# A change to a kernel

A Trainium2 kernel in raw Bass. Each change is traced through the code before it is run; then its result is given, and at the end why.

## The inputs

From the reference program:

~~~python
D_MODEL = 1024
BATCH = 1
SEQ = 512
DEPTH = 2
N_MIXERS = 2
EPS = 1e-6
M_HEADS = 8
M_QK_DIM = D_MODEL // (2 * M_HEADS)
M_V_DIM = D_MODEL // M_HEADS
M_CHUNK = 64
GATE_CAP = 15.0
M_IN = 2 * M_HEADS * M_QK_DIM + M_HEADS * M_V_DIM + D_MODEL + 2 * M_HEADS
A_HEAD_DIM = 64
A_Q_HEADS = D_MODEL // A_HEAD_DIM
A_KV_HEADS = 2
A_GROUP = A_Q_HEADS // A_KV_HEADS
WINDOW = 128
A_BLOCK = 128
A_IN = (A_Q_HEADS + 2 * A_KV_HEADS) * A_HEAD_DIM
D_FF = int(math.ceil(8 * D_MODEL / 3 / 128)) * 128
CONV_W = 3
N_MLSTM_LAYERS = (DEPTH + 1) // 2
N_ATTN_LAYERS = DEPTH // 2
kernel_name = "hybrid_mlstm_swa_sink_convffn"
_drawn_inputs = setup_inputs
def setup_inputs(seed: int = 0) -> dict:
    key = jax.random.key(seed)
    ks = jax.random.split(key, 24)
    nrm = lambda k, shape, s: jax.random.normal(k, shape, jnp.float32) * s
    LM, LA = N_MLSTM_LAYERS, N_ATTN_LAYERS
    f_bias = jnp.broadcast_to(jnp.linspace(3.0, 6.0, M_HEADS), (LM, M_HEADS)) + nrm(ks[2], (LM, M_HEADS), 0.1)
    i_bias = nrm(ks[3], (LM, M_HEADS), 0.1)
    gain = lambda k: 1.0 + nrm(k, (DEPTH, D_MODEL), 0.02)
    return {
        "x": nrm(ks[0], (BATCH, SEQ, D_MODEL), 1.0),
        "m_w_in": nrm(ks[1], (LM, D_MODEL, M_IN), D_MODEL ** -0.5),
        "m_gate_bias": jnp.stack([i_bias, f_bias], axis=1),
        "m_head_norm": 1.0 + nrm(ks[4], (LM, M_HEADS * M_V_DIM), 0.02),
        "m_w_out": nrm(ks[5], (LM, M_HEADS * M_V_DIM, D_MODEL), (M_HEADS * M_V_DIM) ** -0.5),
        "a_w_in": nrm(ks[6], (LA, D_MODEL, A_IN), D_MODEL ** -0.5),
        "a_b_in": nrm(ks[7], (LA, A_IN), 0.02),
        "a_sinks": nrm(ks[8], (LA, A_Q_HEADS), 0.5),
        "a_w_out": nrm(ks[9], (LA, A_Q_HEADS * A_HEAD_DIM, D_MODEL), (A_Q_HEADS * A_HEAD_DIM) ** -0.5),
        "a_b_out": nrm(ks[10], (LA, D_MODEL), 0.02),
        "norm_mix_pre": gain(ks[11]),
        "norm_mix_post": gain(ks[12]),
        "norm_ffn_pre": gain(ks[13]),
        "norm_ffn_post": gain(ks[14]),
        "f_w_up": nrm(ks[15], (DEPTH, D_MODEL, 2 * D_FF), D_MODEL ** -0.5),
        "f_conv_w": nrm(ks[16], (DEPTH, CONV_W, D_FF), CONV_W ** -0.5),
        "f_conv_b": nrm(ks[17], (DEPTH, D_FF), 0.02),
        "f_w_down": nrm(ks[18], (DEPTH, D_FF, D_MODEL), D_FF ** -0.5),
    }
def setup_inputs(seed=0):
    import zlib
    import numpy as np
    out = dict(_drawn_inputs(seed))
    spreads = {}
    factors = {'m_head_norm': 2.68, 'a_sinks': 7.666, 'norm_ffn_post': 3.2, 'f_conv_b': 3.316}
    for name, (base, spread) in spreads.items():
        noise = np.random.default_rng([zlib.crc32(name.encode()), seed]).standard_normal(out[name].shape)
        drawn = base * np.exp(spread * noise) if base else spread * noise
        out[name] = __import__('jax').numpy.asarray(drawn.astype(out[name].dtype))
    for name, factor in factors.items():
        out[name] = (out[name] * factor).astype(out[name].dtype)
    return out
~~~

## The kernel

This version passes the check below. Parts that the changes do not touch are left out, as marked.

~~~python
from contextlib import ExitStack
import concourse.bass as bass
from concourse import mybir
F32 = mybir.dt.float32
F32R = mybir.dt.float32r
BF16 = mybir.dt.bfloat16
ALU = mybir.AluOpType
ACT = mybir.ActivationFunctionType
P = 128
EPS = 1e-6
GATE_CAP = 15.0
MASKED = -1.0e30
# ... lines 13 to 15 left out
def trunk(nc, x, x_turned, columns, m_w_in, m_gate_bias, m_w_out, a_w_in, a_sinks, a_w_out,
          a_b_out, norm_mix_pre, norm_mix_post, norm_ffn_pre, norm_ffn_post, f_w_up, f_w_down, out):
    S, D = x.shape[1], x.shape[2]
    NB = S // P
    KT = D // P
    FF = f_w_down.shape[1]
    FT = FF // P
    MH = m_gate_bias.shape[2]
    DK, DV = D // (2 * MH), D // MH
    DH = 64
    QH = a_sinks.shape[1]
    KVH = (a_w_in.shape[2] // DH - QH) // 2
    HALF = 512
    ROWS = 2 * MH
    NS = 2 * NB
    HG = MH // 2
    AG = 4
    ASTEPS = QH // AG
    assert NB == 4 and KT == 8 and FT == 22 and MH == 8 and DV == P and DK == 64 and KVH == 2
    QK_UNITS, V_UNITS, O_UNITS = 2 * MH * DK // P, MH * DV * D // (P * D), D // P
# ... lines 36 to 38 left out
    G_V = 1 + QK_UNITS
    G_O = G_V + V_UNITS
    G_MOUT = G_O + O_UNITS
# ... lines 42 to 66 left out
        return counted(max(users, default=-1))
    def counted(g):
        return g + 1 + CREDIT
    with ExitStack() as ctx:
        def sb(name, shape, dt=F32):
            return ctx.enter_context(nc.sbuf_tensor(name, shape, dt))
        def sem(name):
            return ctx.enter_context(nc.semaphore(name))
        ps = ctx.enter_context(nc.psum_tensor("ps", [P, 8, HALF], F32))
# ... lines 76 to 83 left out
        arena = sb("arena", [P, 64 * 256 + 40])
        KB = 256
        ident = sb("ident", [P, P])
        causal = sb("causal", [P, P])
        ones = sb("ones", [P, 1])
# ... lines 89 to 94 stand in the diff
        VECS = 2 * 4 * FT + MH + A_UNITS
        vecs = sb("vecs", [P, VECS])
        g_col = sb("g_col", [P, KT])
        rs_col = sb("rs_col", [P, NB])
        u_all = [g[:].rearrange("p (h t) -> p h t", h=MH) for g in (g_post, g_pre)]
# ... lines 100 to 102 left out
        gate_b = sb("gate_b", [P, 2])
        hn_half = sb("hn_half", [P, MH])
        gt = sb("gt", [P, NB, 4, MH])
# ... lines 106 to 112 stand in the diff
        sink = sb("sink", [P, QH])
        asm = sb("asm", [P, 2, 6, AG])
        DV1 = DV + 1
        V = NB * MH * DV1
        v_tok = arena[:, 0:V].rearrange("p (c h v) -> p c h v", c=NB, h=MH)
        o_sig = arena[:, V:V + 16 * KB].rearrange("p (k t) -> p k t", k=KT)
        rows = arena[0:MH, V:V + 16 * KB].rearrange("p (r t) -> p r t", r=8)
        zrow = rows[:, 5]
        Q = V + 16 * KB
        qk_t = arena[:, Q:Q + 16 * KB].rearrange("p (k t) -> p k t", k=QK_UNITS)
        gated = arena[:, Q:Q + 4 * KB].rearrange("p (k t) -> p k t", k=KT)
# ... lines 124 to 133 stand in the diff
        va = arena[:, 20 * KB:22 * KB].rearrange("p (c f) -> p c f", c=NB)
        sc = arena[:, 22 * KB:30 * KB].rearrange("p (b j k) -> p b j k", b=2, j=AG)
        p_t = arena[:, 30 * KB:46 * KB].rearrange("p (b j k) -> p b j k", b=4, j=AG)
        b_out = arena[:, 60 * KB:64 * KB]
        hid = arena[:, 0:44 * KB].rearrange("p (f t) -> p f t", f=FT)
        cv = arena[:, 44 * KB:48 * KB].rearrange("p (b t) -> p b t", b=2)
        tmp = arena[:, 48 * KB:52 * KB]
        zn = arena[:, 52 * KB:60 * KB].rearrange("p (b f) -> p b f", b=2)
# ... lines 142 to 148 stand in the diff
        gate_sum = arena[0:40, Q + 7 * HALF:Q + 8 * HALF]
        hid_pair = [[w[:, 2, j * HALF:(j + 1) * HALF] for w in (w_hi, w_lo)] for j in range(2)]
        raw_in = [sem(f"raw_in{i}") for i in range(4)]
        w_hi_done, w_lo_done, w_used = sem("w_hi_done"), sem("w_lo_done"), sem("w_used")
        x_in = [sem(f"x_in{i}") for i in range(NB)]
        gain_in = sem("gain_in")
        vec_in, const_in, bout_in = sem("vec_in"), sem("const_in"), sem("bout_in")
        xt_in = [sem(f"xt_in{i}") for i in range(1 + KT // 2)]
        g_col_in, w_first_in, wg_in = sem("g_col_in"), sem("w_first_in"), sem("wg_in")
        first_hi, even_hi, even_lo = sem("first_hi"), sem("even_hi"), sem("even_lo")
        x_hi, x_lo, x_sq, sum_done = sem("x_hi"), sem("x_lo"), sem("x_sq"), sem("sum_done")
        ss_mm, rs_done, os_done, oh_mm = sem("ss_mm"), sem("rs_done"), sem("os_done"), sem("oh_mm")
        out_done = sem("out_done")
        half_sq, half_bias, yg_done = sem("half_sq"), sem("half_bias"), sem("yg_done")
        pool_done = sem("pool_done")
        act_chain, dve_chain = sem("act_chain"), sem("dve_chain")
        y_done, rs_post, rs_pre = sem("y_done"), sem("rs_post"), sem("rs_pre")
        yb_done, h_done = sem("yb_done"), sem("h_done")
        zn_done, zt_done, z_hi, z_lo = sem("zn_done"), sem("zt_done"), sem("z_hi"), sem("z_lo")
        cv0, cv1, cv2 = (sem(n) for n in ("cv0", "cv1", "cv2"))
        silu_done, hid_done = sem("silu_done"), sem("hid_done")
# ... lines 170 to 175 stand in the diff
        row_ready = sem("row_ready")
        row_act = sem("row_act")
        e_raw, e_exp, st_mm, w_done, n_mm, num_done, c_done, sq_done = (
            sem(n) for n in ("e_raw", "e_exp", "st_mm", "w_done", "n_mm", "num_done",
                             "c_done", "sq_done"))
        o_tanh, o_done = sem("o_tanh"), sem("o_done")
        fac_dve, fac_act = sem("fac_dve"), sem("fac_act")
        hs_done, ht_mm, gated_done, op_hi, op_lo = (
            sem(n) for n in ("hs_done", "ht_mm", "gated_done", "op_hi", "op_lo"))
        va_mm, va_done, s_mm, mx_done, p_done, pt_mm, pt_done, pv_mm, o_hi, o_lo = (
            sem(n) for n in ("va_mm", "va_done", "s_mm", "mx_done", "p_done", "pt_mm", "pt_done",
                             "pv_mm", "o_hi", "o_lo"))
        pn_done = sem("pn_done")
        qb_mm = sem("qb_mm")
        t_mm, t_hi, t_lo, inv_done = sem("t_mm"), sem("t_hi"), sem("t_lo"), sem("inv_done")
# ... lines 191 to 196 left out
        def products(n):
            last = [G_MOUT + KT, G_DOWN[0] + FT, G_AOUT + KT, G_DOWN[1] + FT][n // NB] - 1
            return (w_used, counted(last)) if n % NB == NB - 1 else (y_done, n - n // NB + 1)
# ... lines 200 to 209 left out
                    ("pre", NB - 1), ("turn", NB - 1, 0), ("turn", NB - 1, 1)]
        AT_STEPS = NB * ASTEPS
        WORK = [[w for w in block_work(s) if w[1] >= 0] for s in range(AT_STEPS + 1)]
# ... lines 213 to 221 stand in the diff
        def a_bank(n):
            return (0, 1, 2, 3, 2, 3, 5, 6, 7, 5)[n]
        def pair(s, j):
# ... lines 225 to 232 left out
        def _(sp):
# ... lines 234 to 237 left out
            def load_free(g):
                last = [q for q in range(g) if SLOT[q] % 4 == SLOT[g] % 4 and DMAS[q]]
                if last:
                    sp.wait_ge(w_lo_done, counted(last[-1]))
            def gains(post, pre):
                if post is not None:
                    nc.sync.dma_start(g_post[:], post.partition_broadcast(P)).then_inc(gain_in, 16)
                if pre is not None:
                    nc.sync.dma_start(g_pre[:], pre.partition_broadcast(P)).then_inc(gain_in, 16)
# ... lines 247 to 260 left out
            sp.wait_ge(pool_done, 1)
# ... lines 262 to 267 left out
            nc.sync.dma_start(sink[:], a_sinks[0].partition_broadcast(P)).then_inc(const_in, 16)
            nc.sync.dma_start(vecs[:], columns[:, KT:]).then_inc(vec_in, 16)
            for n in range(FIRST, QK_UNITS):
                g = g_qk(n)
# ... lines 272 to 279 stand in the diff
                load_free(G_V + n)
                load(G_V + n, w_k[:, 2 * kp:2 * kp + 2, VC + half * HALF:VC + (half + 1) * HALF],
                     raw[:, SLOT[G_V + n] % 4].rearrange("p (k c) -> p k c", k=2))
            OC = VC + MH * DV
            for n in range(O_UNITS):
                load_free(G_O + n)
                load(G_O + n, w_k[:, :, OC + n * P:OC + (n + 1) * P],
                     raw[:, SLOT[G_O + n] % 4].rearrange("p (k c) -> p k c", k=KT))
# ... lines 288 to 297 stand in the diff
                for j in range(4):
                    load_free(up + j)
                    tile = FT * (j % 2) + j // 2
                    load(up + j, w_up[:, :, tile * P:(tile + 1) * P],
                         raw[:, j].rearrange("p (k c) -> p k c", k=KT))
                with sp.Fori(1, FT // 2) as i:
                    for j in range(4):
                        sp.wait_ge(w_lo_done, i * 4 + counted(up + j - 4))
# ... lines 306 to 311 left out
                with sp.Fori(1, (FT - TAIL) // 2) as i:
                    for j in range(2):
                        sp.wait_ge(w_lo_done, i * 2 + counted(down + j - 2))
# ... lines 315 to 320 left out
            sp.wait_ge(zn_done, NB)
# ... lines 322 to 348 left out
            for b in range(NB):
                for half in range(2 if b == NB - 1 else 1):
                    hs = slice(half * HALF, (half + 1) * HALF) if b == NB - 1 else slice(0, D)
                    sp.wait_ge(h_done, 3 * NB + b + half + 1)
                    nc.sync.dma_start(out[0, b * P:(b + 1) * P, hs], h[:, b, hs]).then_inc(out_done, 16)
            sp.wait_ge(out_done, 16 * (NB + 1))
        @block.gpsimd
        def _(pool):
            nc.gpsimd.memset(ones[:], 1.0).then_inc(w_used, CREDIT)
# ... lines 358 to 374 left out
            nc.gpsimd.tensor_scalar(hn_half[:], head_norm, 0.5, None, ALU.mult).then_inc(pool_done, 1)
# ... lines 376 to 379 left out
            pool.wait_ge(row_ready, 2)
            nc.gpsimd.dma_start(u_dram.ap().rearrange("c h t -> h c t"),
                                u_rows[:].rearrange("h (c t) -> h c t", t=P)).then_inc(u_out, 16)
# ... lines 383 to 397 stand in the diff
                pool.wait_ge(w_lo_done, counted(G_AIN + n - 1))
                nc.gpsimd.tensor_tensor(w_lo[:, s], raw[:, s % 4], w_hi[:, s].bitcast(F32),
                                        ALU.subtract).then_inc(w_lo_done, 1)
            for s in range(AT_STEPS):
                b, lo = s % 2, P if s < ASTEPS else 0
                pool.wait_ge(inv_done, s + 1)
                nc.gpsimd.tensor_tensor(sc[:, b, :, lo:], sc[:, b, :, lo:],
                                        asm[:, b, 5].unsqueeze(2).to_broadcast([P, AG, 2 * P - lo]),
                                        ALU.mult).then_inc(pn_done, 1)
        @block.scalar
        def _(act):
            chain = [0]
            def link(ins):
                chain[0] += 1
                ins.then_inc(act_chain, 1)
                act.wait_ge(act_chain, chain[0])
            def split_hi(g):
                s = SLOT[g]
                act.wait_ge(raw_in[s % 4], landed(g))
                act.wait_ge(w_used, freed(g))
                nc.scalar.copy(w_hi[:, s], raw[:, s % 4]).then_inc(w_hi_done, 1)
# ... lines 419 to 423 left out
            def norm_post(n, b, bank, biased=False):
# ... lines 425 to 427 left out
                else:
                    act.wait_ge(*products(n))
# ... lines 430 to 448 left out
            for k in range(KT):
                m, cols = k // 2, slice(k % 2 * HALF, (k % 2 + 1) * HALF)
# ... lines 451 to 467 left out
            nc.scalar.activation(rs_row, rs_row, ACT.Exp, scale=-0.5).then_inc(rs_done, 1)
            link(nc.scalar.activation(rs_col[:], ps[:, 7, 0:NB], ACT.Ln, scale=1.0 / D, bias=eps_col[:, 0:1]))
            nc.scalar.activation(rs_col[:], rs_col[:], ACT.Exp, scale=-0.5).then_inc(rs_done, 1)
# ... lines 471 to 478 left out
            nc.scalar.activation(rows[:, 2], rows[:, 1], ACT.Ln, scale=1.0, bias=1.0)\
                .then_inc(row_act, 1)
            nc.scalar.preload_act_table_set(EXP_TANH_SET)
            act.wait_ge(row_ready, 2)
            for c in range(NB):
                cs = slice(c * P, (c + 1) * P)
                nc.scalar.activation(rows[:, 5, cs], rows[:, 4, cs], ACT.Exp,
                                     bias=u_rows[:, (c + 1) * P - 1:(c + 1) * P])
                nc.scalar.activation(rows[:, 6, cs], u_rows[:, cs], ACT.Exp,
                                     bias=decay[:, 0, c:c + 1])
            nc.scalar.activation(decay[:, 2], decay[:, 1], ACT.Exp)
# ... lines 490 to 499 stand in the diff
            for n in range(V_UNITS + 1):
                split_hi(G_V + n)
            act.wait_ge(gt_done, 1)
            def gated_hi(c, half):
                act.wait_ge(gated_done, 2 * c + half + 1)
                ks = slice(4 * half, 4 * half + 4)
                nc.scalar.copy(act_hi[:, ks, c * P:(c + 1) * P], gated[:, ks]).then_inc(op_hi, 1)
            def rms_heads(n, cols):
                act.wait_ge(fac_dve, n)
                link(nc.scalar.activation(fac[:, 1, cols], fac[:, 1, cols], ACT.Ln, scale=1.0 / DV,
# ... lines 510 to 544 stand in the diff
            for k in range(6, KT):
                split_hi(G_MOUT + k)
            for half in range(2):
# ... lines 548 to 566 left out
            def ffn(l):
                up, down = G_UP[l], G_DOWN[l]
                def hi_pair(i, t):
                    for q in range(2):
# ... lines 571 to 573 left out
                        act.wait_ge(w_used, i * 4 + counted(g - 4))
                        nc.scalar.copy(w_hi[:, 4 + s], raw[:, s]).then_inc(w_hi_done, 1)
                def conv(i, t):
                    f = i * 2 + t
                    act.wait_ge(w_used, i * 4 + counted(up + 2 * t))
                    nc.scalar.activation(cv[:, t], ps[:, 2 * t], ACT.Identity,
                                         scale=taps[l][:, 2, bass.ds(f, 1)],
# ... lines 581 to 650 left out
            def probs(s):
                b, blk = s % 2, s // ASTEPS
                lo = P if blk == 0 else 0
# ... lines 654 to 658 left out
            def turned(s):
                b, blk = s % 4, s // ASTEPS
                act.wait_ge(pt_mm, s + 1)
                lo = P if blk == 0 else 0
# ... lines 663 to 714 left out
        def _(dve):
            chain = [0]
            def link(ins):
                chain[0] += 1
                ins.then_inc(dve_chain, 1)
                dve.wait_ge(dve_chain, chain[0])
            def split_lo(g):
                s = SLOT[g]
                dve.wait_ge(w_hi_done, g + 1)
                nc.vector.tensor_tensor(w_lo[:, s], raw[:, s % 4], w_hi[:, s].bitcast(F32),
                                        ALU.subtract).then_inc(w_lo_done, 1)
# ... lines 726 to 761 left out
            for k in range(KT):
                m, cols = k // 2, slice(k % 2 * HALF, (k % 2 + 1) * HALF)
# ... lines 764 to 771 left out
                if k >= 1:
                    if k >= 2:
                        dve.wait_ge(sum_done, k - 1)
                    nc.vector.tensor_tensor(sq_sum, sq_sum, sq_new[:, k % 2], ALU.add).then_inc(sum_done, 1)
# ... lines 776 to 784 left out
            dve.wait_ge(w_used, counted(G_GATE))
            link(nc.vector.tensor_copy(gate_lo, ps[64:104, 5]))
            link(nc.vector.tensor_tensor(gate_sum, ps[0:40, 5], gate_lo, ALU.add))
            dve.wait_ge(rs_done, 1)
# ... lines 789 to 795 stand in the diff
            link(nc.vector.tensor_scalar(rows[:, 0], rows[:, 0], GATE_CAP, None, ALU.mult))
            link(nc.vector.tensor_scalar(rows[:, 1], rows[:, 2], -1.0, None, ALU.mult))
            link(nc.vector.tensor_tensor_scan(rows[:, 3], rows[:, 1], rows[:, 0], 0.0, ALU.add, ALU.max))
            for c in range(NB):
                cs = slice(c * P, (c + 1) * P)
# ... lines 801 to 814 left out
            dve.wait_ge(row_act, 2)
            dve.wait_ge(pool_done, 8)
            nc.vector.tensor_tensor(dsel[:], decay[:, 2].unsqueeze(1).to_broadcast([MH, MH, NB]),
                                    ident[0:MH, 0:MH].unsqueeze(2).to_broadcast([MH, MH, NB]),
                                    ALU.mult).then_inc(dsel_done, 1)
            dve.wait_ge(tr_mm, 1)
            link(nc.vector.tensor_copy(gt[:].rearrange("p c q h -> p (c q h)"), ps[:, 0, 0:NB * 4 * MH]))
# ... lines 822 to 831 stand in the diff
                                        ps[:, 4 + b].rearrange("p (h v) -> p h v", v=DV),
                                        rs_col[:, b:b + 1], None, ALU.mult).then_inc(v_done, 1)
            for n in range(2, V_UNITS):
# ... lines 835 to 848 left out
            dve.wait_ge(gt_done, 1)
            for b in range(NB):
                if b == 1:
                    split_lo(G_O)
                copy_v(1, b)
            def scale_o(s, ready, lo=0, hi=S):
# ... lines 855 to 908 stand in the diff
                link(nc.vector.reciprocal(fac[:, 0, cols], dm[:, c0:c1].rearrange("p c h -> p (c h)")))
                link(nc.vector.tensor_tensor(fac[:, 2, cols], fac[:, 0, cols], fac[:, 0, cols], ALU.mult))
                nc.vector.tensor_tensor(fac[:, 1, cols], fac[:, 2, cols],
                                        s2[:, c0:c1].rearrange("p c h -> p (c h)"),
                                        ALU.mult).then_inc(fac_dve, 1)
            def finish_factors(n, c0, c1):
                cols = slice(c0 * MH, c1 * MH)
                dve.wait_ge(fac_act, n)
                link(nc.vector.tensor_tensor(fac[:, 0, cols], fac[:, 0, cols], fac[:, 1, cols], ALU.mult))
            def scale_heads(c):
                hv = v_tok[:, c, :, 0:DV]
                f = fac[:, 0, c * MH:(c + 1) * MH].unsqueeze(2).to_broadcast([P, MH, DV])
                nc.vector.tensor_tensor(hv, hv, f, ALU.mult).then_inc(hs_done, 1)
            def gate_heads(c, half):
# ... lines 923 to 927 left out
                nc.vector.tensor_tensor(gated[:, ks], ps[:, 2 * (c % 2) + half]
                                        .rearrange("p (k t) -> p k t", t=P),
                                        o_sig[:, ks, c * P:(c + 1) * P], ALU.mult).then_inc(gated_done, 1)
            def gated_lo(c, half):
                dve.wait_ge(op_hi, 2 * c + half + 1)
                ks = slice(4 * half, 4 * half + 4)
                nc.vector.tensor_tensor(act_lo[:, ks, c * P:(c + 1) * P], gated[:, ks],
# ... lines 935 to 961 stand in the diff
            gate_heads(0, 1)
            scale_o(NS - 1, (w_used, counted(G_O + NS - 1)), S // 2, S)
            split_lo(G_MOUT + 3)
# ... lines 965 to 1001 left out
            def ffn(l):
# ... lines 1003 to 1029 left out
                def lo_hid(n):
                    dve.wait_ge(hid_hi, l * FT + n + 1)
                    j = n - (FT - TAIL)
                    hi, lo = (act_hi[:, j], act_lo[:, j]) if j >= 0 else hid_pair[n]
# ... lines 1034 to 1114 left out
            def masked_max(s):
                b, blk = s % 2, s // ASTEPS
                lo = P if blk == 0 else 0
# ... lines 1118 to 1120 left out
                for j in range(AG):
                    _, t, g = pair(s, j)
# ... lines 1123 to 1201 left out
        def _(pe):
# ... lines 1203 to 1221 left out
            def first_units(k):
                m, cols = k // 2, k % 2 * HALF
                pe.wait_ge(x_hi, k + 1)
                pe.wait_ge(*rounded(k))
                for n in range(FIRST):
                    cs = slice(cols + n * P, cols + (n + 1) * P)
                    nc.tensor.matmul(ps[:, n], w_hi[:, m, cs], act_hi[:, k], start=(k == 0), stop=False)
                pe.wait_ge(x_lo, k + 1)
                for n in range(FIRST):
                    cs = slice(cols + n * P, cols + (n + 1) * P)
                    nc.tensor.matmul(ps[:, n], w_hi[:, m, cs], act_lo[:, k], start=False, stop=False)
                pe.wait_ge(*((even_lo, m + 1) if k % 2 == 0 else (w_lo_done, counted(m))))
                for n in range(FIRST):
                    cs = slice(cols + n * P, cols + (n + 1) * P)
# ... lines 1236 to 1261 left out
            def v_unit(n):
# ... lines 1263 to 1283 left out
                ins.then_inc(w_used, 1)
            v_unit(0)
            pe.wait_ge(row_act, 2)
# ... lines 1287 to 1296 left out
            for n in range(2, V_UNITS):
                c = n - 2
                if c < NB:
                    if c >= 2:
                        pe.wait_ge(kw_done, c - 1)
                    else:
                        pe.wait_ge(pj_used, QK_UNITS)
                    for t in range(HG):
                        ins = nc.tensor.transpose(ps[:, 1 + c % 2, t * P:(t + 1) * P],
# ... lines 1306 to 1350 stand in the diff
                    ins = nc.tensor.transpose(ps[:, bank + k // 4, (k % 4) * P:(k % 4 + 1) * P],
                                              v_tok[:, c, k, 0:DV], ident[:])
                ins.then_inc(ht_mm, 1)
            pe.wait_ge(kw_done, NB)
            pe.wait_ge(gt_done, 1)
            keys(0)
            pe.wait_ge(v_done, 2 * NB)
            for s in range(NS):
                g = G_O + s
                pe.wait_ge(w_lo_done, counted(g))
                if s >= 2:
# ... lines 1362 to 1372 stand in the diff
                for k in ks:
                    s = SLOT[g0 + k]
                    for half in range(2):
                        hs = slice(half * HALF, (half + 1) * HALF)
# ... lines 1377 to 1381 left out
                    if last:
                        ins.then_inc(w_used, 1)
                if not last and k == KT - 1:
                    ins.then_inc(y_done, 1)
            def out_block(c, bank, ks):
                for k in ks:
                    pe.wait_ge(op_lo, 2 * c + k // 4 + 1)
                    pe.wait_ge(w_lo_done, counted(G_MOUT + k))
                    out_part(c, bank, G_MOUT, [k], c == NB - 1)
            for c in range(NB):
# ... lines 1392 to 1395 left out
                bank = 4 + 2 * (c % 2)
# ... lines 1397 to 1403 left out
            def ffn(l, blocks_done, turn_last):
# ... lines 1405 to 1421 left out
                def down_part(s, pair, b, half, start, stop):
                    bs = slice(b * P, (b + 1) * P)
                    hs = slice(half * HALF, (half + 1) * HALF)
                    dst = ps[:, 2 * b + half]
                    hi, lo = pair
# ... lines 1427 to 1496 left out
            def scores(s):
# ... lines 1498 to 1501 left out
                lo = P if blk == 0 else 0
                for j in range(AG):
                    _, t, g = pair(s, j)
                    pr = slice(g * DH, (g + 1) * DH)
# ... lines 1506 to 1610 left out
def kernel(**inputs):
# ... lines 1612 to 1617 left out
    for name in _INS:
        a = np.ascontiguousarray(inputs[name])
        arrays[f"in_{name}"] = a
        args.append(nc.dram_tensor(f"in_{name}", a.shape, mybir.dt.from_np(a.dtype),
                                   kind="ExternalInput").ap())
# ... lines 1623 to 1627 left out
~~~

## The check

Each version is built for the chip and then run in the instruction-level simulator with its race detector on. The run must end, and the outputs must be finite and agree with the reference within bounds. A version can fail by a data race, a semaphore race, a deadlock, NaN or inf, wrong values, a read of memory that it has not written, or a refusal by the build. The simulator fills memory that was never written with NaN and refuses most reads of bytes that still belong to an earlier tile.

## Change 1, to the kernel above

~~~diff
--- before.py
+++ after.py
@@ -89,6 +89,7 @@
         band = sb("band", [P, 2 * P])
         u_rows = sb("u_rows", [MH, S])
         u_dram = nc.dram_tensor("u_dram", [NB, MH, P], F32, kind="Internal")
+        s_dram = nc.dram_tensor("s_dram", [MH, S], F32, kind="Internal")
         junk = sb("junk", [P, HG, P], BF16)
         stat = sb("stat", [P, 2, 4])
         eps_col = sb("eps_col", [P, 1])
@@ -106,7 +107,7 @@
         dm = sb("dm", [P, NB, MH])
         s2 = sb("s2", [P, NB, MH])
         fac = sb("fac", [P, 3, NB * MH])
-        dtmp = sb("dtmp", [P, HG])
+        dtmp = sb("dtmp", [P, MH])
         decay_own = sb("decay_own", [P, HG, NB])
         decay = sb("decay", [MH, 3, NB])
         dsel = sb("dsel", [MH, MH, NB])
@@ -124,10 +125,11 @@
         K = Q + 16 * KB
         kw = arena[:, K:K + 8 * KB].rearrange("p (c f) -> p c f", c=NB)
         E = K + 8 * KB
-        ew = arena[:, E:E + 4 * KB].rearrange("p (b t q) -> p b t q", b=2, t=HG)
+        ew = arena[:, E:E + 8 * KB].rearrange("p (b h q) -> p b h q", b=2, h=MH)
         I = E + 4 * KB
-        itmp = arena[:, I:I + HG * DV1].rearrange("p (t q) -> p t q", t=HG)
-        C = arena[:, I + HG * DV1:I + 2 * HG * DV1].rearrange("p (t q) -> p t q", t=HG)
+        h_flat = h[:].rearrange("p b f -> p (b f)")
+        s_all = h_flat[:, D:D + HG * 3 * P].rearrange("p (t q) -> p t q", t=HG)
+        C = h_flat[:, D + HG * 3 * P:D + HG * 3 * P + HG * DV1].rearrange("p (t q) -> p t q", t=HG)
         q_t = arena[:, 0:16 * KB].rearrange("p (k t) -> p k t", k=KT)
         k_t = arena[:, 16 * KB:18 * KB]
         v_t = arena[:, 18 * KB:20 * KB]
@@ -142,7 +144,7 @@
         wg = arena[:, I:I + 2 * 32 * KT].rearrange("p (k c) -> p k c", k=KT)
         wg_pack = w_hi[:, 7].rearrange("p (k c) -> p k c", k=KT)
         x_t = h[:].rearrange("p b (j t) -> p (b j) t", t=S)
-        rs_row = h[:, NB - 1, 0:S]
+        rs_row = h[:, NB - 1, S:]
         sq_sum = arena[:, K:K + S]
         sq_new = arena[:, K + S:K + 3 * S].rearrange("p (b t) -> p b t", b=2)
         gate_lo = arena[0:40, Q + 6 * HALF:Q + 7 * HALF]
@@ -170,6 +172,7 @@
         hid_hi, hid_lo = sem("hid_hi"), sem("hid_lo")
         pj_used = sem("pj_used")
         u_out, u_in = sem("u_out"), [sem(f"u_in{i}") for i in range(2)]
+        s_out, s_in, qs_done = sem("s_out"), sem("s_in"), sem("qs_done")
         tr_mm, gt_done, dsel_done, dec_mm, kt_mm, kw_done = (
             sem(n) for n in ("tr_mm", "gt_done", "dsel_done", "dec_mm", "kt_mm", "kw_done"))
         v_mm, v_done = sem("v_mm"), sem("v_done")
@@ -213,9 +216,9 @@
         TURNS = [w for ws in WORK for w in ws if w[0] == "turn"]
         def turn_bank(n):
             return 5 - (n % 2 if n >= len(TURNS) - 4 else 0)
-        def four(s):
-            return [(s % 2 * 2 + t, g, 4 * (s % 2) + 2 * t + g) for t in range(2) for g in range(2)]
-        INTRA, INTER = (2, 5), (3, 4)
+        PAIRS = [(t, g, 2 * t + g) for t in range(HG) for g in range(2)]
+        def out_at(t, g):
+            return 2 + 2 * (t // 2) + g, slice(t % 2 * DV1, (t % 2 + 1) * DV1)
         STATE = slice(2 * DV1, 3 * DV1)
         def qk_bank(n):
             return n if n < FIRST else (6, 7, 1, 2)[n - FIRST]
@@ -272,8 +275,7 @@
                 load_free(g)
                 load(g, w_k[:, :, n * P:(n + 1) * P], raw[:, SLOT[g] % 4].rearrange("p (k c) -> p k c", k=KT))
             sp.wait_ge(sum_done, KT - 1)
-            for b in range(NB - 1):
-                nc.sync.dma_start(h[:, b], x[0, b * P:(b + 1) * P]).then_inc(x_in[b], 16)
+            nc.sync.dma_start(h[:, 0], x[0, 0:P]).then_inc(x_in[0], 16)
             VC = 2 * MH * DK
             for n in range(V_UNITS):
                 half, kp = n // 4, n % 4
@@ -288,10 +290,11 @@
             for k in range(KT):
                 load_free(G_MOUT + k)
                 load(G_MOUT + k, m_w_out[0, k * P:(k + 1) * P])
-            sp.wait_ge(e_raw, NS)
+            sp.wait_ge(e_raw, NB)
             gains(norm_mix_post[0], norm_ffn_pre[0])
             sp.wait_ge(os_done, O_UNITS + 1)
-            nc.sync.dma_start(h[:, NB - 1], x[0, (NB - 1) * P:]).then_inc(x_in[NB - 1], 16)
+            for b in range(1, NB):
+                nc.sync.dma_start(h[:, b], x[0, b * P:(b + 1) * P]).then_inc(x_in[b], 16)
             def ffn_loads(l):
                 up, down = G_UP[l], G_DOWN[l]
                 w_up = f_w_up[l].rearrange("(k p) n -> p k n", p=P)
@@ -383,15 +386,29 @@
             pool.wait_ge(u_out, 16)
             for c in range(2):
                 u_everywhere(c)
+            pool.wait_ge(row_act, 2)
+            nc.gpsimd.dma_start(s_dram.ap(), rows[:, 6]).then_inc(s_out, 16)
+            pool.wait_ge(s_out, 16)
+            for g in range(2):
+                nc.gpsimd.dma_start(s_all[g * DK:(g + 1) * DK], s_dram.ap()
+                                    .rearrange("(t g) q -> g t q", g=2)[g][:, P:].partition_broadcast(DK))\
+                    .then_inc(s_in, 16)
+            pool.wait_ge(s_in, 32)
             for n in range(O_UNITS):
                 if n in (2, 4):
-                    pool.wait_ge(e_raw, n)
+                    pool.wait_ge(e_raw, n // 2)
                     u_everywhere(n // 2 + 1)
                 for half in range(2 if n == O_UNITS - 1 else 1):
                     ts = slice(half * S // 2, (half + 1) * S // 2) if n == O_UNITS - 1 else slice(0, S)
                     pool.wait_ge(o_tanh, n + half + 1)
                     nc.gpsimd.tensor_scalar(o_sig[:, n, ts], o_sig[:, n, ts], hn_half[:, n:n + 1],
                                             hn_half[:, n:n + 1], ALU.mult, ALU.add).then_inc(o_done, 1)
+                if n in (1, 3, 5):
+                    c = n // 2 + 1
+                    pool.wait_ge(st_mm, c + 1)
+                    q_c = qk_t[:, 0:HG, c * P:(c + 1) * P]
+                    nc.gpsimd.tensor_tensor(q_c, q_c, s_all[:, :, (c - 1) * P:c * P], ALU.mult)\
+                        .then_inc(qs_done, 1)
             for n in range(2, 4):
                 s = SLOT[G_AIN + n]
                 pool.wait_ge(w_hi_done, G_AIN + n + 1)
@@ -490,10 +507,10 @@
             nc.scalar.activation(rows[:, 7], rows[:, 3], ACT.Exp, scale=-1.0).then_inc(row_act, 1)
             def squares(s):
                 c = s // 2
-                act.wait_ge(num_done, s + 1)
+                act.wait_ge(num_done, s // 2 + 1)
                 if s >= 1:
                     act.wait_ge(sq_done, s)
-                for n, (_, _, hd) in enumerate(four(s)):
+                for n, hd in enumerate(range(4 * (s % 2), 4 * (s % 2) + 4)):
                     ins = nc.scalar.activation(junk[:, n], v_tok[:, c, hd, 0:DV],
                                                ACT.Square, accum_out=s2[:, c, hd:hd + 1])
                 ins.then_inc(sq_done, 1)
@@ -510,35 +527,42 @@
                                           bias=eps_col[:, 0:1]))
                 nc.scalar.activation(fac[:, 1, cols], fac[:, 1, cols], ACT.Exp, scale=-0.5)\
                     .then_inc(fac_act, 1)
-            for s in range(NS):
-                act.wait_ge(e_raw, s + 1)
-                nc.scalar.activation(ew[:, s % 2], ew[:, s % 2], ACT.Exp).then_inc(e_exp, 1)
-                if s < NS - 1:
-                    split_hi(G_O + s + 1)
-                if s == NS - 2:
+            def exponents(c):
+                act.wait_ge(e_raw, c + 1)
+                nc.scalar.activation(ew[:, c % 2], ew[:, c % 2], ACT.Exp).then_inc(e_exp, 1)
+            def tanh_o(n, count, lo=0, hi=S):
+                act.wait_ge(os_done, count)
+                nc.scalar.activation(o_sig[:, n, lo:hi], o_sig[:, n, lo:hi], ACT.Tanh, scale=0.5)\
+                    .then_inc(o_tanh, 1)
+            exponents(0)
+            for c in range(NB):
+                split_hi(G_O + 2 * c + 1)
+                if c >= 1:
+                    squares(2 * c - 2)
+                tanh_o(2 * c, 2 * c + 1)
+                if c < NB - 1:
+                    exponents(c + 1)
+                    split_hi(G_O + 2 * c + 2)
+                else:
                     for k in range(2):
                         split_hi(G_MOUT + k)
-                if s == NS - 1:
-                    for k in range(2, 4):
-                        split_hi(G_MOUT + k)
-                    squares(s - 1)
-                    act.wait_ge(os_done, s + 1)
-                    nc.scalar.activation(o_sig[:, s, 0:S // 2], o_sig[:, s, 0:S // 2], ACT.Tanh, scale=0.5)\
-                        .then_inc(o_tanh, 1)
-                    gated_hi(0, 0)
-                if s == NS - 3:
+                if c >= 1:
+                    squares(2 * c - 1)
+                if c < NB - 1:
+                    tanh_o(2 * c + 1, 2 * c + 2)
+                if c == NB - 2:
                     nc.scalar.preload_act_table_set(LN_EXP_SET)
                     rms_heads(1, slice(0, 2 * MH))
                     nc.scalar.preload_act_table_set(EXP_TANH_SET)
-                lo = S // 2 if s == NS - 1 else 0
-                act.wait_ge(os_done, s + (2 if lo else 1))
-                nc.scalar.activation(o_sig[:, s, lo:], o_sig[:, s, lo:], ACT.Tanh, scale=0.5)\
-                    .then_inc(o_tanh, 1)
-                if 1 <= s < NS - 1:
-                    squares(s - 1)
+            tanh_o(NS - 1, NS, 0, S // 2)
+            for k in range(2, 4):
+                split_hi(G_MOUT + k)
+            gated_hi(0, 0)
+            tanh_o(NS - 1, NS + 1, S // 2, S)
             nc.scalar.preload_act_table_set(LN_EXP_SET)
             split_hi(G_MOUT + 4)
             gated_hi(0, 1)
+            squares(NS - 2)
             squares(NS - 1)
             split_hi(G_MOUT + 5)
             rms_heads(2, slice(2 * MH, NB * MH))
@@ -789,7 +813,12 @@
             nc.vector.tensor_tensor(gate_sum, gate_sum, rs_row[0:40], ALU.mult).then_inc(row_ready, 1)
             def copy_qk(n):
                 dve.wait_ge(w_used, counted(g_qk(max(n, FIRST - 1))))
-                nc.vector.tensor_tensor(qk_t[:, n], ps[:, qk_bank(n)], rs_row, ALU.mult).then_inc(pj_used, 1)
+                if n < HG:
+                    ins = nc.vector.scalar_tensor_tensor(qk_t[:, n], ps[:, qk_bank(n)], DK ** -0.5, rs_row,
+                                                         ALU.mult, ALU.mult)
+                else:
+                    ins = nc.vector.tensor_tensor(qk_t[:, n], ps[:, qk_bank(n)], rs_row, ALU.mult)
+                ins.then_inc(pj_used, 1)
             for n in range(FIRST):
                 copy_qk(n)
             dve.wait_ge(row_act, 1)
@@ -822,10 +851,9 @@
             dve.wait_ge(dec_mm, 1)
             for g in range(2):
                 pr = slice(g * DK, (g + 1) * DK)
-                nc.vector.tensor_copy(decay_own[pr], ps[pr, 3, 0:MH * NB]
-                                      .rearrange("p (t g c) -> p t g c", g=2, c=NB)[:, :, g])
-            nc.vector.tensor_scalar(gt[:, :, 2], gt[:, :, 2], DK ** -0.5, None, ALU.mult)\
-                .then_inc(gt_done, 1)
+                ins = nc.vector.tensor_copy(decay_own[pr], ps[pr, 3, 0:MH * NB]
+                                            .rearrange("p (t g c) -> p t g c", g=2, c=NB)[:, :, g])
+            ins.then_inc(gt_done, 1)
             def copy_v(half, b):
                 dve.wait_ge(*values(half, b))
                 nc.vector.tensor_scalar(v_tok[:, b, 4 * half:4 * half + 4, 0:DV],
@@ -855,54 +883,41 @@
                 dve.wait_ge(*ready)
                 nc.vector.tensor_tensor(o_sig[:, s, lo:hi], ps[:, 6 + s % 2, lo:hi], rs_row[:, lo:hi],
                                         ALU.mult).then_inc(os_done, 1)
-            def weights(s):
-                c = s // 2
+            def weights(c):
                 dve.wait_ge(u_in[c % 2], 16 * (c // 2 + 1))
-                for t, g, hd in four(s):
+                for t, g, hd in PAIRS:
                     ins = nc.vector.scalar_tensor_tensor(
-                        ew[:, s % 2, 2 * g + t % 2], u_all[c % 2][:, hd], gt[:, c, 0, hd:hd + 1],
+                        ew[:, c % 2, HG * g + t], u_all[c % 2][:, hd], gt[:, c, 0, hd:hd + 1],
                         causal[:], ALU.add, ALU.min)
                 ins.then_inc(e_raw, 1)
-            def weigh(s):
-                dve.wait_ge(e_exp, s + 1)
-                dve.wait_ge(st_mm, s + 1)
-                e = ew[:, s % 2].rearrange("p (g t) q -> p g (t q)", g=2)
-                nc.vector.scalar_tensor_tensor(e, ps[:, 0:2, 0:2 * P], DK ** -0.5, e, ALU.mult,
-                                               ALU.mult).then_inc(w_done, 1)
-            def state(s):
-                c, own = s // 2, slice(2 * (s % 2), 2 * (s % 2) + 2)
+            def weigh(c):
+                dve.wait_ge(e_exp, c + 1)
+                dve.wait_ge(st_mm, c + 1)
+                e = ew[:, c % 2].rearrange("p (g t) q -> p g (t q)", g=2)
+                nc.vector.tensor_tensor(e, ps[:, 0:2], e, ALU.mult).then_inc(w_done, 1)
+            def state(c):
                 if c == NB - 1:
                     return
-                dve.wait_ge(n_mm, s + 1)
-                new = ps[:, INTRA[0]:INTRA[1] + 1:INTRA[1] - INTRA[0], STATE]
+                dve.wait_ge(n_mm, c + 1)
+                new = ps[:, 2:2 + HG, STATE]
                 if c == 0:
-                    ins = nc.vector.tensor_copy(C[:, own], new)
+                    ins = nc.vector.tensor_copy(C, new)
                 else:
-                    dec = decay_own[:, own, c].unsqueeze(2).to_broadcast([P, 2, DV1])
-                    link(nc.vector.tensor_tensor(C[:, own], C[:, own], dec, ALU.mult))
-                    ins = nc.vector.tensor_tensor(C[:, own], C[:, own], new, ALU.add)
+                    dec = decay_own[:, :, c].unsqueeze(2).to_broadcast([P, HG, DV1])
+                    link(nc.vector.tensor_tensor(C, C, dec, ALU.mult))
+                    ins = nc.vector.tensor_tensor(C, C, new, ALU.add)
                 ins.then_inc(c_done, 1)
-            def outputs(s):
-                c, hs = s // 2, slice(4 * (s % 2), 4 * (s % 2) + 4)
-                def products(banks):
-                    return ps[:, banks[0]:banks[1] + 1:banks[1] - banks[0], 0:2 * DV1]\
-                        .rearrange("p g (t v) -> p g t v", v=DV1)
-                dve.wait_ge(n_mm, s + 1)
-                out = v_tok[:, c, hs].rearrange("p (t g) v -> p g t v", g=2)
-                scaled = itmp[:].rearrange("p (g t) v -> p g t v", g=2)
-                if c > 0:
-                    s_inter = gt[:, c, 2, hs].rearrange("p (t g) -> p g t", g=2)
-                    link(nc.vector.tensor_tensor(scaled, products(INTER),
-                                                 s_inter.unsqueeze(3).to_broadcast([P, 2, 2, DV1]),
-                                                 ALU.mult))
-                    ins = nc.vector.tensor_tensor(out, products(INTRA), scaled, ALU.add)
-                else:
-                    ins = nc.vector.tensor_copy(out, products(INTRA))
+            def outputs(c):
+                dve.wait_ge(n_mm, c + 1)
+                for a in range(2):
+                    ins = nc.vector.tensor_copy(
+                        v_tok[:, c, 4 * a:4 * a + 4].rearrange("p (b g) v -> p g b v", g=2),
+                        ps[:, 2 + 2 * a:4 + 2 * a, 0:2 * DV1].rearrange("p g (b v) -> p g b v", v=DV1))
                 ins.then_inc(num_done, 1)
-                dve.wait_ge(num_done, s + 1)
-                den = v_tok[:, c, hs, DV]
+                dve.wait_ge(num_done, c + 1)
+                den = v_tok[:, c, :, DV]
                 link(nc.vector.scalar_tensor_tensor(dtmp[:], den, -1.0, den, ALU.mult, ALU.max))
-                link(nc.vector.tensor_tensor(dm[:, c, hs], dtmp[:], gt[:, c, 3, hs], ALU.max))
+                link(nc.vector.tensor_tensor(dm[:, c], dtmp[:], gt[:, c, 3], ALU.max))
             def head_factors(c0, c1):
                 cols = slice(c0 * MH, c1 * MH)
                 dve.wait_ge(sq_done, 2 * c1)
@@ -935,27 +950,28 @@
                                         act_hi[:, ks, c * P:(c + 1) * P].bitcast(F32), ALU.subtract)\
                     .then_inc(op_lo, 1)
             weights(0)
-            for s in range(NS):
-                if s >= 1:
-                    outputs(s - 1)
-                    state(s - 1)
-                weigh(s)
-                if s + 1 < NS:
-                    weights(s + 1)
-                    split_lo(G_O + s + 1)
-                if s == NS - 2:
-                    for k in range(2):
-                        split_lo(G_MOUT + k)
-                if s == NS - 3:
+            for c in range(NB):
+                if c >= 1:
+                    outputs(c - 1)
+                    state(c - 1)
+                weigh(c)
+                split_lo(G_O + 2 * c + 1)
+                if c < NB - 1:
+                    weights(c + 1)
+                else:
+                    finish_factors(1, 0, 2)
+                    scale_heads(0)
+                scale_o(2 * c, (w_used, counted(G_O + 2 * c)))
+                if c < NB - 1:
+                    split_lo(G_O + 2 * c + 2)
+                    scale_o(2 * c + 1, (w_used, counted(G_O + 2 * c + 1)))
+                if c == NB - 2:
                     head_factors(0, 2)
-                if s < NS - 1:
-                    scale_o(s, (w_used, counted(G_O + s)))
-                else:
-                    scale_o(s, (oh_mm, 1), 0, S // 2)
-            finish_factors(1, 0, 2)
-            scale_heads(0)
+            split_lo(G_MOUT)
+            scale_o(NS - 1, (oh_mm, 1), 0, S // 2)
+            split_lo(G_MOUT + 1)
             split_lo(G_MOUT + 2)
-            outputs(NS - 1)
+            outputs(NB - 1)
             gate_heads(0, 0)
             scale_heads(1)
             gated_lo(0, 0)
@@ -1306,45 +1322,43 @@
                                                   qk_t[:, HG + t, c * P:(c + 1) * P], ident[:])
                     ins.then_inc(kt_mm, 1)
                 v_unit(n)
-            def keys(s):
-                cs = slice(s // 2 * P, (s // 2 + 1) * P)
-                if s >= 1:
-                    pe.wait_ge(w_done, s)
-                for t, g, hd in four(s):
+            def keys(c):
+                cs = slice(c * P, (c + 1) * P)
+                if c >= 1:
+                    pe.wait_ge(w_done, c)
+                for t, g, hd in PAIRS:
                     pr = slice(g * DK, (g + 1) * DK)
-                    ins = nc.tensor.matmul(ps[:, g, (t % 2) * P:(t % 2 + 1) * P], qk_t[pr, HG + t, cs],
-                                           qk_t[pr, t, cs], start=True, stop=True)
+                    ins = nc.tensor.matmul(ps[:, g, t * P:(t + 1) * P], qk_t[pr, HG + t, cs], qk_t[pr, t, cs],
+                                           start=True, stop=True)
                 ins.then_inc(st_mm, 1)
-            def combine(s):
-                c = s // 2
+            def combine(c):
                 cs = slice(c * P, (c + 1) * P)
-                if s >= 1:
-                    pe.wait_ge(num_done, s)
-                    k = min(s, NS - 2)
-                    pe.wait_ge(c_done, k)
                 if c > 0:
-                    for t, g, hd in four(s):
+                    pe.wait_ge(num_done, c)
+                    pe.wait_ge(c_done, c)
+                    pe.wait_ge(qs_done, c)
+                    for t, g, hd in PAIRS:
                         pr = slice(g * DK, (g + 1) * DK)
-                        nc.tensor.matmul(ps[:, INTER[g], (t % 2) * DV1:(t % 2 + 1) * DV1],
-                                         qk_t[pr, t, cs], C[pr, t], start=True, stop=True)
-                if s < NS - 1:
-                    keys(s + 1)
+                        bank, cols = out_at(t, g)
+                        nc.tensor.matmul(ps[:, bank, cols], qk_t[pr, t, cs], C[pr, t], start=(t % 2 == 0),
+                                         stop=False)
                 if c < NB - 1:
-                    for t, g, hd in four(s):
+                    keys(c + 1)
+                    for t, g, hd in PAIRS:
                         pr = slice(g * DK, (g + 1) * DK)
-                        nc.tensor.matmul(ps[pr, INTRA[t % 2], STATE], kw[:, c, hd * DK:(hd + 1) * DK],
-                                         v_tok[:, c, hd], start=True, stop=True)
-                pe.wait_ge(w_done, s + 1)
-                for t, g, hd in four(s):
-                    ins = nc.tensor.matmul(ps[:, INTRA[g], (t % 2) * DV1:(t % 2 + 1) * DV1],
-                                           ew[:, s % 2, 2 * g + t % 2], v_tok[:, c, hd],
-                                           start=True, stop=True)
+                        nc.tensor.matmul(ps[pr, 2 + t, STATE], kw[:, c, hd * DK:(hd + 1) * DK],
+                                         v_tok[:, c, hd], start=(c == 0), stop=False)
+                pe.wait_ge(w_done, c + 1)
+                for t, g, hd in PAIRS:
+                    bank, cols = out_at(t, g)
+                    ins = nc.tensor.matmul(ps[:, bank, cols], ew[:, c % 2, HG * g + t], v_tok[:, c, hd],
+                                           start=False, stop=(t % 2 == 1))
                 ins.then_inc(n_mm, 1)
             def turn_heads(c):
                 bank = 2 * (c % 2)
                 pe.wait_ge(hs_done, c + 1)
                 if c == 1:
-                    pe.wait_ge(num_done, NS)
+                    pe.wait_ge(num_done, NB)
                 if c >= 2:
                     pe.wait_ge(gated_done, 2 * (c - 1))
                 for k in range(KT):
@@ -1362,11 +1376,13 @@
                     pe.wait_ge(os_done, s - 1)
                 if s < NS - 1:
                     project(SLOT[g], 6 + s % 2).then_inc(w_used, 1)
-                    combine(s)
+                    if s % 2:
+                        combine(s // 2)
                 else:
                     project(SLOT[g], 6 + s % 2, 0, S // 2).then_inc(oh_mm, 1)
-                    combine(s)
+                    combine(NB - 1)
                     turn_heads(0)
+                    pe.wait_ge(os_done, NS)
                     project(SLOT[g], 6 + s % 2, S // 2, S).then_inc(w_used, 1)
             def out_part(c, bank, g0, ks, last):
                 cs = slice(c * P, (c + 1) * P)
~~~

### Trace

1. Hunks in order.
- `s_dram` [8, 512] is added.
- `dtmp` widens to [P, 8].
- `ew` grows to 8*KB while `I` stays at E+4*KB; `itmp` goes; `s_all` and `C` move into `h`.
- `rs_row` moves to `h[:, 3, 512:]`.
- Semaphores `s_out`, `s_in`, `qs_done` are added.
- `PAIRS` and `out_at` replace `four`; output banks become 2 to 5.
- SP loads only `h[:, 0]` early, and blocks 1 to 3 after `os_done` 9; its `e_raw` wait becomes 4.
- Pool moves `rows[:, 6]` through DRAM into `s_all` and scales q in place.
- ACT loop runs per chunk; `squares` waits `num_done` s//2+1.
- `copy_qk` folds in DK**-0.5; `gt_done` moves onto the last `decay_own` copy.
- DVE `weights`, `weigh`, `state`, `outputs` and the loop run per chunk.
- PE `keys` and `combine` accumulate inter and intra products in PSUM; a wait on `os_done` 8 is added.

2. Layout of `h`. `s_all` covers floats 1024 to 2559, `C` 2560 to 3075 (4*129 = 516), `rs_row` 3584 to 4095. Block 3 starts at 3072, so the old `rs_row` would have met the tail of `C`; the move clears it. All three alias `x_t`, whose readers precede `w_used counted(G_GATE)` and `rs_done`, hence `row_act` 2. In the arena `ew[:, 1]` now starts at E+4*KB = I, over `wg`. The `wg` readers are left out; `weights(1)` comes long after `wg_pack` fed the gate product. Arena end: E = 4128+4096+4096+2048 = 14368, plus 2048 = 16416, within 16424.

3. Source of `s_dram`. The Pool DMA reads `rows[:, 6]` after `pool.wait_ge(row_act, 2)`. ACT writes `rows[:, 6, cs]`, then `rows[:, 7]` with `.then_inc(row_act, 1)`. The Trainium skill, "PSUM — Partial Sum Buffer", gives ScalarE a strict FIFO queue, and PE already reads the rows on the same count. The read side of data arrival is closed.

4. Who overwrites those bytes? `rows = arena[0:MH, V:V + 16 * KB]` with r=8 and `o_sig = arena[:, V:V + 16 * KB]` with k=8 are the same bytes: `rows[:, 6]` is `o_sig[0:8, 6]`. `scale_o(6)` writes it at c=3. Is the DMA ordered before that write? Chain: `s_out` 16, then `s_in` 32, then Pool `.then_inc(qs_done, 1)`, then `pe.wait_ge(qs_done, c)` in `combine(1)`, then `n_mm` 2, then DVE `outputs(1)` at c=2, ahead of `scale_o(6)`. Ordered.

5. In-place scaling of q. Pool at n=1, 3, 5 takes c=1, 2, 3, waits `st_mm` 2, 3, 4, so `keys(c)` has read the unscaled q. `keys(1)` is issued in `combine(0)`, `keys(2)` in `combine(1)`, `keys(3)` in `combine(2)`. Inter matmuls wait `qs_done` c. `s_all[g*64.., t]` holds head 2t+g, tokens 128 on, matching `qk_t[pr, t]`. The k columns are untouched. Does a cycle form? `qs_done` 1 needs `o_tanh` 2, which needs `os_done` 2, from `scale_o(1)` after project 1; `st_mm` 2 needs `w_done` 1. Pool n=2 waits `e_raw` 1, n=4 `e_raw` 2. `qs_done` 2 needs `o_tanh` 4, `scale_o(3)`, project 3, issued before `combine(1)`. ACT reaches `tanh_o(3, 4)` after `squares(1)` (`num_done` 1) and `split_hi(G_O + 4)`. `weights(2)` needs `u_everywhere(2)` at Pool n=2, already issued. No cycle appears; at c=2 `rms_heads(1)` waits `fac_dve` 1, which needs `sq_done` 4, issued earlier on ACT.

6. Accumulation bits, c=0. `out_at` puts (t, g) in bank 2+2*(t//2)+g, columns 0:129 or 129:258; STATE is 258:387. State matmuls write `ps[pr, 2 + t, STATE]` with `start=True`: g=0 clears quadrants 0 and 1, g=1 quadrants 2 and 3 of each bank 2 to 5. The same PSUM page says a first matmul clears bits for the bank on the quadrants written. Intra matmuls with `start=False` find clear bits and overwrite. For c=1, 2: bank 2 gets t=0 (start, clears all) then t=1 (clear bits, overwrites); state overwrites; intra adds. For c=3 likewise without state. Values are right.

7. Row tiles. Inter matmuls with g=0 and g=1 use different row tiles and different banks, since the bank includes g. In `keys`, bank g. State matmuls are column tiles with K=128. No row-tile collision.

8. Do prior readers release banks 2 to 5? For c≥1, `num_done` c and `c_done` c cover `outputs` and `state`. For c=0 `combine` waits neither `num_done` nor `c_done`; bank 4, now written in `combine(0)` rather than at s=2, was read by `copy_v(1, b)` from `ps[:, 4 + b]`, and `pe.wait_ge(v_done, 2 * NB)` closes that. Bank 3 is read by the `decay_own` copies, closed by `pe.wait_ge(gt_done, 1)`; bank 2 by the kw step, closed by `kw_done` 4.

9. Removed `gt` scaling. `gt_done` now follows the last `decay_own` copy, after the linked `gt` copy. `decay_own` is read in `state(1)` on DVE, after `dve.wait_ge(gt_done, 1)`. Closed.

10. `ew` reuse. `weights(c+1)` writes `ew[:, (c+1)%2]`, last read by intra of c−1; `outputs(c-1)` waited `n_mm` c earlier in the same trip. `weigh(c)` waits `e_exp` and `st_mm` c+1; `keys(c+1)` waits `w_done` c+1. `u_everywhere(2)` waits `e_raw` 1, `(3)` waits `e_raw` 2. Sound.

11. `C` on DVE. `state(1)` reads `C` written by `state(0)` with `c_done`; DVE itself never waits `c_done`. Between them, PE waits `c_done` 1 and DVE waits `n_mm` 2. Ordered through PE.

12. Late load of `h[:, 1..3]` after `os_done` 9. It overwrites `s_all`, `C`, `rs_row`. `os_done` 9 is the last `scale_o`, on DVE after `outputs(3)` waited `n_mm` 4, which follows `qs_done` 3, `c_done` 3 and all inter matmuls. Closed.

13. Bank 7 second half. `scale_o(7, (oh_mm, 1), 0, 256)` reads bank 7 and gives `os_done` 8; PE now waits 8 before writing columns 256 on. It needs `finish_factors`/`scale_heads(0)` and `split_lo(G_MOUT)`, none dependent on later PE work. `turn_heads(0)` writes banks 0 and 1 after `w_done` 4. `squares(0..1)` finish before `scale_heads(0)` via `fac_act`. ACT `gated_hi(0, 0)` precedes `squares(6)`; DVE `gate_heads(0, 0)` needs `o_done` and `ht_mm`, not `sq_done` 8. `gated` overlays `qk_t[:, 0:2]`, written after `n_mm` 4.

14. Slots. `split_hi(G_O + 2c + 1)` waits `freed`, whose rule is partly left out; `split_hi(G_MOUT + 2..3)` at the end follow `os_done` 8 and DVE's `split_lo(G_MOUT + 2)` waits them before `outputs(3)`; a slot they need from unit 7 might cycle, but the order against project 7's second half is unchanged in effect from before, where they also preceded `gated_hi(0, 0)`, and after `combine(3)` PE's final project needs only `os_done` 8 and `hs_done` 1, neither behind them.

15. Legality. `ps[:, 0:2]` is one PSUM input of 1024 floats; the `outputs` views have three free dims; the Pool multiply is SBUF only; the broadcast DMA has 512-byte runs. Counts of semaphores grow by three.

16. Weighing. No certain fault is found. The riskiest new access is the in-place scaling of q with `s_all` inside `h`, closed by `pool.wait_ge(st_mm, c + 1)`, `pe.wait_ge(qs_done, c)` and `sp.wait_ge(os_done, O_UNITS + 1)`. Remaining exposure lies in left-out lines. The version is expected to pass.

Verdict before the run: it passes the check (chance of passing: 66 in 100).

### Result

The version passed the check. It also gave the right result on a Trainium2 chip.

## Why change 1 passed

A near version failed with a data race:

~~~text
PsumBankConflict: PSUM bank conflict (core 0): PE WRITE(ps) and the earlier DVE READ(ps) both use PSUM bank 7, partitions 0-31, and nothing orders them: the earlier instruction is DVE instruction #156 and engine PE is only synchronized with DVE instructions through #153.
Prior Instruction I-1807 : DVE TensorTensor wait:S[oh_mm]>=1 out=[dt.float32@arena_set+7712:[[16424, 128], [1, 256]]] in=[dt.float32@ps_set+3584:[[4096, 128], [1, 256]], dt.float32@h_set+3584:[[4096, 128], [1, 256]]] op=AluOpType.mult  update:S[os_done]++1
[cut]
~~~

From that version to this one:

~~~diff
--- before.py
+++ after.py
@@ -1383,4 +1383,5 @@
                     combine(NB - 1)
                     turn_heads(0)
+                    pe.wait_ge(os_done, NS)
                     project(SLOT[g], 6 + s % 2, S // 2, S).then_inc(w_used, 1)
             def out_part(c, bank, g0, ks, last):
~~~

The tightest place is PSUM bank 7 in the last projection unit: s = 7, bank 6 + 7 % 2 = 7. PE fills columns 0:256 and signals `oh_mm`; DVE reads them in `scale_o(NS - 1, (oh_mm, 1), 0, S // 2)`, the eighth `os_done` increment; PE then writes columns 256:512. The bytes are disjoint, but the Trainium skill, "PSUM — Partial Sum Buffer", states that a TensorE write and a VectorE read in one bank and quadrant collide even at different columns, with an error status and wrong data.

The old code ordered the pair indirectly: that `scale_o` came before `scale_heads(0)`, whose `hs_done` PE awaits in `turn_heads(0)`. The change moves `scale_heads(0)` ahead of it, so the chain ends too early. `pe.wait_ge(os_done, NS)` restores the order. It forms no cycle: between `scale_heads(0)` and that read DVE needs unit 6, `oh_mm` and `split_lo(G_MOUT)`, which also preceded that read in the old code.

The near version lacks this line. Its message names the reader, I-1807: it waits `oh_mm` >= 1, reads 256 floats at `ps_set+3584` (7 × 512) and updates `os_done`. It is DVE #156, while PE was synchronized only through #153, likely `scale_heads(0)`. The PE write is cut from the message; it is likely the second-half `project`.

The trace in hindsight. The forecast was right. Step 13 decided it: it tied the bank 7 read to `os_done` 8 and found PE waiting for it, though it did not note that the reorder of `scale_heads(0)` made the wait necessary. Step 8 holds: the old writes to the `INTER` banks 3 and 4 ran only for c > 0, first at s = 2. Step 15 is false in one number: the broadcast DMA reads `[:, P:]` of 512-float rows, so its runs are 384 floats, 1536 bytes, not 512. Step 14 is inexact in "waits them": `split_lo(G_MOUT + 2)` waits `w_hi_done` only for `split_hi(G_MOUT + 2)`, not for the next unit. Neither slip touches the verdict. Steps 2 (`wg` readers), 8 (kw bank), 13 (`gate_heads` waits) and 14 (`freed`, `SLOT`) rested on left-out lines. The pass settles the slot-cycle doubt of step 14 and the accumulation-bit argument of step 6; the chip run gave right values as well.

To carry over. When a change reorders one engine's instructions around a PSUM bank filled in halves, check that the writer of the second half still waits for the reader of the first, since an order carried through another semaphore can be lost. Disjoint columns of one bank and quadrant do not exempt the pair.
